# A change to a kernel

A Trainium2 kernel in raw Bass. Each change is traced through the code before it is run; then its result is given, and at the end why.

## The inputs

From the reference program:

~~~python
D_MODEL = 1024
BATCH = 1
SEQ = 512
DEPTH = 1
GRID_W = 64
CTX_LEN = 256
FF_HALF = 2816
F_GROUPS = 4
F_GROUP_DIM = 128
F_WIDTH = F_GROUPS * F_GROUP_DIM
M_HEADS = 4
M_HEAD_DIM = 256
M_WIDTH = M_HEADS * M_HEAD_DIM
CONV_K = 3
CHUNK = 128
N_ADA = 9
EPS = 1e-6
COL_F = 0
COL_Q = COL_F + F_WIDTH
COL_K = COL_Q + M_WIDTH
COL_V = COL_K + M_WIDTH
COL_O = COL_V + M_WIDTH
COL_GATES = COL_O + M_WIDTH
COL_BR = COL_GATES + 4 * M_HEADS
IN_WIDTH = COL_BR + 2 * D_MODEL
DN_HEADS = 8
DN_HEAD_DIM = 128
DN_DIM = DN_HEADS * DN_HEAD_DIM
DN_CHUNK = 64
CONV_WIDTH = 4
SGU_GROUPS = 8
SGU_GROUP_DIM = 128
SGU_DIM = SGU_GROUPS * SGU_GROUP_DIM
SGU_CHUNK = 128
N_GROUPS = 4
EXPERTS_PER_GROUP = 4
N_EXPERTS = N_GROUPS * EXPERTS_PER_GROUP
TOP_K_IN_GROUP = 2
EXPERT_FF = 256
DEEPNORM_ALPHA = (2.0 * DEPTH) ** 0.25
DEEPNORM_BETA = (8.0 * DEPTH) ** -0.25
LN_EPS = 1e-5
NORM_EPS = 1e-6
PROJ_SIZES = (3 * DN_DIM, DN_DIM, DN_HEADS, DN_HEADS, 2 * SGU_DIM, D_MODEL, D_MODEL)
def setup_inputs(seed=0):
    out = dict(first_inputs(seed))
    for name, value in second_inputs(seed + 1).items():
        if name != "x":
            out[name + "_2"] = value
    return out
def setup_inputs(seed=0):
    import zlib
    import numpy as np
    out = dict(_drawn_inputs(seed))
    spreads = {}
    factors = {'conv_b': 36.957,
     'head_g': 2.782,
     'sgu_ln_g_2': 5.486,
     'sgu_ln_b_2': 30.532,
     'router_group_b_2': 6.702,
     'router_expert_b_2': 29.398,
     'ln2_b_2': 2.851,
     'dn_norm_g_2': 2.803,
     'spatial_b_2': 2.76}
    for name, (base, spread) in spreads.items():
        noise = np.random.default_rng([zlib.crc32(name.encode()), seed]).standard_normal(out[name].shape)
        drawn = base * np.exp(spread * noise) if base else spread * noise
        out[name] = __import__('jax').numpy.asarray(drawn.astype(out[name].dtype))
    for name, factor in factors.items():
        out[name] = (out[name] * factor).astype(out[name].dtype)
    return out
~~~

## The kernel

This version passes the check below. Parts that the changes do not touch are left out, as marked.

~~~python
import numpy as np
import concourse.bass as bass
from concourse import mybir
F32 = mybir.dt.float32
F32R = mybir.dt.float32r
ALU = mybir.AluOpType
ACT = mybir.ActivationFunctionType
ds = bass.ds
P = 128
D = 1024
KT = D // P
T = 512
TC = 256
W = T + TC
# ... lines 15 to 18 left out
DH = 256
# ... lines 20 to 32 left out
ALPHA = 2.0 ** 0.25
# ... lines 34 to 39 left out
TMP = CONST + 4608
MAIN = TMP + 5 * W * 4 + 1024
# ... lines 42 to 58 left out
START = {}
_at = 0
for _n, _s, _f in STREAM:
    START[_n] = (_at, _at + _s)
# ... lines 63 to 66 left out
class Stage:
    def __init__(self, e, name):
        self.e, self.nc, self.name, self.used = e, e.nc, name, []
    def sem(self, name):
        s = self.nc.alloc_semaphore(f"{self.name}_{name}")
        self.used.append(s)
        return s
    def sb(self, name, shape, offset, dt=F32):
        size = int(np.prod(shape[1:])) * 4
        assert offset + size <= LIMIT, (self.name, name, offset + size - LIMIT)
        return self.nc.alloc_sbuf_tensor_at(f"{self.name}_{name}", shape, dt, offset=offset)
# ... lines 78 to 83 left out
def slots(eng, a, b, body, straight=False):
# ... lines 85 to 103 left out
    sp, e.loaded_upto = (e.loaded_upto, min(upto + 2, NSLOTS)), max(e.loaded_upto, min(upto + 2, NSLOTS))
# ... lines 105 to 132 left out
    e.nc.tensor.matmul(out, wh, xh, start=first, stop=False)
    e.nc.tensor.matmul(out, wh, xl, start=False, stop=False)
    return e.nc.tensor.matmul(out, wl, xh, start=False, stop=last)
def pe_feature_major(e, p, kt, ntile, xh, xl, ctx, between=None, ready=None):
    done = None
    order = [(n, k) for k in range(kt) for n in range(ntile)] if ready is not None else \
        [(n, k) for n in range(ntile) for k in range(kt)]
    for n, k in order:
# ... lines 141 to 145 left out
        done = three_pass(e, e.bank[2 * p + n][:, :], e.whi[p][:, at:at + P], e.wlo[p][:, at:at + P],
                          xh[:, k, 0:T], xl[:, k, 0:T], k == 0, k == kt - 1)
    if ctx:
        for n in range(ntile):
            for k in range(kt):
                at = (n * kt + k) * P
                done = three_pass(e, e.bank[4 + p][:, n * TC:(n + 1) * TC], e.whi[p][:, at:at + P],
                                  e.wlo[p][:, at:at + P], xh[:, k, T:W], xl[:, k, T:W], k == 0, k == kt - 1)
    return done
def pe_token_major(e, p, ncol, xh, xl, ctx):
    done = None
    for t in range(NCH + (NCC if ctx else 0)):
        bank = e.bank[2 * p + t // 2] if t < NCH else e.bank[4 + p]
        out = bank[:, (t % 2) * ncol:(t % 2 + 1) * ncol]
        for k in range(KT):
# ... lines 161 to 164 left out
            done = e.nc.tensor.matmul(out, xl[:, k, tok], e.whi[p][:, col], start=False, stop=k == KT - 1)
    return done
def parts_of(w):
    return [(slice(0, T), 0)] + ([(slice(T, W), 1)] if w == W else [])
NSTRIP = 4
SLOT = 2 * P
EARLY = 9
PER_STEP = 3
class Conditioning:
    def __init__(self, e):
        self.e, self.st = e, Stage(e, "cond")
        self.SC = self.st.sb("sc", [P, KT, 32], MAIN + 141312)
        self.PS = self.st.sb("ps", [P, 2], MAIN + 142336)
        self.ring = [self.st.sb(f"ring{r}", [P, KT * SLOT], MAIN + r * 8192) for r in range(PER_STEP)]
        self.part = [self.st.sb(f"part{r}", [P, SLOT], TMP + 4 * W * 4 + r * SLOT * 4) for r in range(4)]
        self.landed = [self.st.sem(f"landed{r}") for r in range(PER_STEP)]
        self.used, self.parted, self.turned, self.mixed, self.chain = (
            self.st.sem(n) for n in ("used", "parted", "turned", "mixed", "chain"))
        self.steps = (ADA * D // SLOT - EARLY) // PER_STEP
        assert EARLY + PER_STEP * self.steps == ADA * D // SLOT
# ... lines 185 to 249 left out
def prologue(e):
    st = Stage(e, "ada")
    nc = e.nc
    e.cond = cond = Conditioning(e)
    ring = [st.sb(f"w{r}", [P, KT * SLOT], MAIN + 24576 + r * 8192) for r in range(EARLY)]
# ... lines 255 to 258 left out
        st.sem(n) for n in ("params_in", "x_in", "used", "parted", "turned", "silu", "ones_set", "consts_set", "chain"))
    out = [e.bank[r // 2][:, (r % 2) * SLOT:(r % 2 + 1) * SLOT] for r in range(EARLY)]
    e.x0 = x
    e.rstd0, act_stats, dve_stats, pe_stats = rms_stats(e, st, W, x)
# ... lines 263 to 317 left out
def rms_stats(e, st, w, x):
    nc = e.nc
    sq = [st.sb(f"sq{r}", [P, w], TMP + r * W * 4) for r in range(2)]
    acc = st.sb("acc", [P, w], TMP + 2 * W * 4)
    rstd = st.sb("rstd", [P, w], TMP + 4 * W * 4)
    squared, summed, mean_ready, std_ready, rstd_ready = (
        st.sem(n) for n in ("squared", "summed", "mean_ready", "std_ready", "rstd_ready"))
    def act_part(act):
        for k in range(KT):
            if k >= 2:
                act.wait_ge(summed, k - 1)
            nc.scalar.activation(sq[k % 2][:, :], x[:, k, :], ACT.Square).then_inc(squared, 1)
        act.wait_ge(mean_ready, 1)
        for c, s in parts_of(w):
            last = nc.scalar.activation(acc[:, c], e.bank[6 + s][:, 0:c.stop - c.start], ACT.Sqrt,
                                        bias=e.eps[:, 0:1])
        last.then_inc(std_ready, 1)
    def dve_part(dve):
        for k in range(KT):
            dve.wait_ge(squared, k + 1)
            if k == 0:
                nc.vector.tensor_copy(acc[:, :], sq[0][:, :]).then_inc(summed, 1)
            else:
                dve.wait_ge(summed, k)
                nc.vector.tensor_tensor(acc[:, :], acc[:, :], sq[k % 2][:, :], ALU.add).then_inc(summed, 1)
        dve.wait_ge(std_ready, 1)
        nc.vector.reciprocal(rstd[:, :], acc[:, :]).then_inc(rstd_ready, 1)
        dve.wait_ge(rstd_ready, 1)
    def pe_part(pe):
        pe.wait_ge(summed, KT)
        for c, s in parts_of(w):
            last = nc.tensor.matmul(e.bank[6 + s][:, 0:c.stop - c.start], e.mean_ones[:, :], acc[:, c],
                                    start=True, stop=True)
        last.then_inc(mean_ready, 1)
    return rstd, act_part, dve_part, pe_part
class RunningSum:
    def __init__(self, e, st, w, squares):
        self.e, self.squares = e, squares
        if squares:
            self.sq = [st.sb(f"run_sq{r}", [P, w], TMP + r * W * 4) for r in range(2)]
            self.squared = st.sem("run_squared")
        self.acc = st.sb("run_acc", [P, w], TMP + 4 * W * 4)
        self.summed = st.sem("run_summed")
    def dve_start(self, dve):
        self.e.nc.vector.memset(self.acc[:, :], 0.0).then_inc(self.summed, 1)
    def act(self, act, y, i, p, g):
        if self.squares:
            act.wait_ge(self.e.acc_free, g + 1)
            self.e.nc.scalar.activation(self.sq[p][:, :], y, ACT.Square).then_inc(self.squared, 1)
    def dve(self, dve, y, i, p, g):
        if self.squares:
            dve.wait_ge(self.squared, i + 1)
        else:
            dve.wait_ge(self.e.acc_free, g + 1)
        dve.wait_ge(self.summed, i + 1)
# ... lines 373 to 392 stand in the diff
        nc, e = self.e.nc, self.e
# ... lines 394 to 481 stand in the diff
def ffn(e, name, up, down, w, htiles, uh, ul, y, hid_at, front=None, late_load=None, cond=None):
    st = Stage(e, name)
    nc = e.nc
    hh = st.sb("hh", [P, htiles, w], hid_at, F32R)
    hl = st.sb("hl", [P, htiles, w], hid_at + htiles * w * 4, F32R)
    sil = [st.sb(f"sil{r}", [P, w], TMP + r * W * 4) for r in range(2)]
    v = [st.sb(f"v{r}", [P, w], TMP + (2 + r) * W * 4) for r in range(2)]
    silu_ready, hi_ready, lo_ready, loaded = (st.sem(n) for n in ("silu_ready", "hi_ready", "lo_ready", "loaded"))
# ... lines 490 to 493 left out
    with nc.Block() as block:
        @block.sync
        def _(sp):
# ... lines 497 to 499 left out
            if cond is not None:
                for i in range(1, cond.steps + 1):
                    feed_sp(e, sp, (fed, fed + 1))
                    if i == 1:
                        sp.wait_ge(front.normed, KT)
# ... lines 505 to 515 left out
        def _(pe):
            if front is not None:
                front.pe(pe)
            for half in range(2):
                def up_slot(nm, i, p, g, ih, gh, ready=None):
                    pe_slot_begin(e, pe, g)
                    pe_feature_major(e, p, KT, 2, uh, ul, ctx, ready=ready).then_inc(e.slot_done, 1)
                g0, g1 = START[f"{up}{half}"]
                if front is not None and half == 0:
                    slots(pe, g0, g0 + 1, lambda *s: up_slot(*s, ready=lambda k: pe.wait_ge(front.lo_ready, k + 1)))
# ... lines 526 to 613 left out
class Product:
    def __init__(self, seg, pe_body, act_body=None, dve_body=None, ready=None, act_start=None, dve_start=None,
                 sp_start=None, sp_end=None, stages=(), straight=False):
        self.straight = straight
        self.seg, self.pe_body, self.act_body, self.dve_body, self.ready = seg, pe_body, act_body, dve_body, ready
        self.act_start, self.dve_start, self.sp_start, self.sp_end, self.stages = (
            act_start, dve_start, sp_start, sp_end, stages)
# ... lines 621 to 673 left out
        for st in r.stages:
            st.close()
def project_1(e, uh, ul, K, Q, V, XF, bias_tok, front, rows):
    st = Stage(e, "proj")
# ... lines 678 to 682 left out
    GR = rows.GR
# ... lines 684 to 688 left out
    with nc.Block() as block:
# ... lines 690 to 702 left out
        def _(pe):
# ... lines 704 to 718 left out
            x0, x1 = START["wxf"]
# ... lines 720 to 723 left out
        def _(act):
# ... lines 725 to 730 left out
            nc.scalar.activation(GR[:, T:W], e.bank[4 + g0 % 2][:, 0:TC], ACT.Identity,
                                 bias=e.params[:, at:at + 1]).then_inc(e.acc_free, 1)
            def features(dst, w, bias_at, conv_at, m0):
                def body(nm, i, p, g, ih, gh):
                    act.wait_ge(e.slot_done, g + 1)
                    for n in range(2):
                        last = nc.scalar.activation(raw[n][:, 0:T], e.bank[2 * p + n][:, :], ACT.Identity,
                                                    bias=column(bias_at, i, n))
# ... lines 739 to 756 left out
        def _(dve):
# ... lines 758 to 802 left out
            x0, x1 = START["wxf"]
# ... lines 804 to 816 left out
class Fourier:
    def __init__(self, e, XF, yh, yl, at, c_at, uh, ul):
        self.e, self.st, self.XF, self.yh, self.yl, self.uh, self.ul = e, Stage(e, "four"), XF, yh, yl, uh, ul
        sb = self.st.sb
        self.dft_t, self.dft_c = sb("dft_t", [P, 2, NCH, T], at), sb("dft_c", [P, 2, P], c_at)
        self.AB = sb("ab", [P, 2, 4, T], at + 16384)
        self.y = [sb(f"y{r}", [P, T], TMP + r * T * 4) for r in range(2)]
        self.const_in, self.ab_psum, self.ab_ready, self.y_psum, self.y_ready, self.hi_ready, self.lo_ready, self.u_in = (
            self.st.sem(n) for n in ("const_in", "ab_psum", "ab_ready", "y_psum", "y_ready", "hi_ready", "lo_ready",
                                     "u_in"))
        self.dft_in = [self.st.sem(f"dft_in{s}") for s in range(2)]
# ... lines 828 to 875 left out
class ScanRows:
    def __init__(self, e, GR, LF, B, RM, ZERO, MP, GC, AE):
        self.e, self.st = e, Stage(e, "rows")
        self.GR, self.LF, self.B, self.RM, self.ZERO, self.MP, self.GC, self.AE = GR, LF, B, RM, ZERO, MP, GC, AE
        self.pre_ready, self.abs_ready, self.exp_ready, self.ln_ready, self.rows_ready, self.col_psum, self.col_ready, \
            self.chain = (self.st.sem(n) for n in ("pre_ready", "abs_ready", "exp_ready", "ln_ready", "rows_ready",
                                                   "col_psum", "col_ready", "chain"))
        self.linked = 0
        self.cut = [[(slice(32 * d, 32 * d + MH), slice(c, c + P)) for c, _ in STEPS[d]] for d in range(2)]
# ... lines 885 to 903 left out
    def dve_sums(self, dve):
        nc, R, link = self.e.nc, 36, self.link
        GR, LF, B, RM, ZERO = self.GR, self.LF, self.B, self.RM, self.ZERO
# ... lines 907 to 917 left out
    def dve_step(self, dve, j):
        nc, link, walk = self.e.nc, self.link, self.walk
        GR, LF, B, RM, MP = self.GR, self.LF, self.B, self.RM, self.MP
# ... lines 921 to 931 left out
    def dve_rows(self, dve):
        B, RM = self.B, self.RM
# ... lines 934 to 938 left out
        for m, (rows, bank, at) in enumerate(((self.LF, 6, 0), (self.B, 6, n * R), (self.GR, 7, 0))):
# ... lines 940 to 951 left out
def scan(e, Q, K, V, C, S, HT, RM, LF, GC, AE, DEC, SEL, MASK, tnum_at, four):
    st = Stage(e, "scan")
    nc = e.nc
    NV = DH + 1
    R, NC = 36, NCH + NCC
# ... lines 957 to 968 left out
    RD = [st.sb(f"rd{r}", [P, 2, MH], tnum_at + 2 * 4128 + r * 32) for r in range(2)]
    sel_in, zeroed, dec_psum, dec_ready, turned, kept, bc_done, w1_done, wm_done, sw_done, kw_done, num_done, inter_done, aged, upd_done,         c_done, t_done, rd_done, h_first, h_scaled, h_again, chain = (
# ... lines 971 to 984 left out
    with nc.Block() as block:
# ... lines 986 to 1069 left out
        def _(act):
            def keep(n):
# ... lines 1072 to 1074 left out
                nc.scalar.activation(out, e.bank[2 + n % 4][:, :].rearrange("p (m c) -> p m c", c=P), ACT.Copy,
                                     scale=DH ** -0.5).then_inc(kept, 1)
            def weigh(g):
# ... lines 1078 to 1084 left out
                if upd[g]:
# ... lines 1086 to 1089 left out
                    for h in range(MH):
                        last = nc.scalar.activation(KW[g % 2][:, h, :].rearrange("p (t c) -> p t c", c=P),
                                                    K[:, 2 * h:2 * h + 2, c:c + P], ACT.Copy,
                                                    scale=WM[:, h, end:end + 1])
# ... lines 1094 to 1105 left out
            def settle(g):
# ... lines 1107 to 1109 left out
                for h in range(MH):
                    last = nc.scalar.activation(HT[:, ch, h * DH:(h + 1) * DH], TN[r][:, h, 0:DH], ACT.Copy,
                                                scale=RD[r][:, 1, h:h + 1])
# ... lines 1113 to 1149 left out
        def _(dve):
            done = [0]
# ... lines 1152 to 1222 left out
class TurnGate:
    def __init__(self, e, name, x, heads, rstd, gain, gate, oh, ol, factor=None):
        self.e, self.st, self.heads, self.wide, self.factor = e, Stage(e, name), heads, D // heads, factor
        self.x, self.rstd, self.gain, self.gate, self.oh, self.ol = x, rstd, gain, gate, oh, ol
        self.stats = self.st.sb("stats", [P, NCH, heads, 6], TMP)
        self.mv = self.st.sb("mv", [P, NCH * heads, 2], TMP + 1024)
        self.ms, self.sd = (self.st.sb(n, [P, NCH * heads], TMP + 1280 + m * 128) for m, n in enumerate(("ms", "sd")))
        self.v = [self.st.sb(f"v{b}", [P, T], TMP + 1536 + b * T * 4) for b in range(2)]
        self.chain, self.ms_ready, self.sd_ready, self.scaled, self.turned, self.v_ready, self.hi_ready, self.lo_ready = (
            self.st.sem(n) for n in ("chain", "ms_ready", "sd_ready", "scaled", "turned", "v_ready", "hi_ready",
                                     "lo_ready"))
    def dve_norm(self, dve):
        nc, done = self.e.nc, [0]
# ... lines 1236 to 1284 left out
    def dve(self, dve, i):
# ... lines 1286 to 1288 left out
        for n in range(2):
            dve.wait_ge(self.turned, 2 * i + n + 1)
            nc.vector.scalar_tensor_tensor(self.v[n][:, :], self.e.bank[6 + n][:, :], self.gain(i, n),
                                           tile2(self.gate, i, n), ALU.mult, ALU.mult).then_inc(self.v_ready, 1)
        for n in range(2):
            dve.wait_ge(self.hi_ready, 2 * i + n + 1)
            nc.vector.tensor_tensor(tile2(self.ol, i, n), self.v[n][:, :], tile2(self.oh, i, n).bitcast(F32),
                                    ALU.subtract).then_inc(self.lo_ready, 1)
def column_of(e, at, i, n):
    return e.params[:, at + 2 * i + n:at + 2 * i + n + 1] if isinstance(i, int) else e.params[:, ds(at + n + 2 * i, 1)]
def tile2(t, i, n):
    return t[:, 2 * i + n, :] if isinstance(i, int) else t[:, ds(n + 2 * i, 1), :].rearrange("p a w -> p (a w)")
def product_act(e, seg, xh, xl, out, func, bias=None, norm=None, norm_ready=None, **more):
    def pe_body(pe, p, i, ready):
        return pe_feature_major(e, p, KT, 2, xh, xl, False, between=norm and (lambda: norm.pe(pe, i)), ready=ready)
    def act_body(act, i, p, g):
# ... lines 1305 to 1307 left out
        for n in range(2):
            b = {} if bias is None else {"bias": column_of(e, PARAM_AT[bias], i, n)}
            last = e.nc.scalar.activation(tile2(out, i, n), e.bank[2 * p + n][:, :], func, **b)
        last.then_inc(e.acc_free, 1)
    def start(eng):
        eng.wait_ge(e.acc_free, norm_ready)
# ... lines 1314 to 1319 left out
    return Product(seg, pe_body, act_body, **more)
def product_gate(e, seg, kt, xh, xl, gate, ready=None):
    def dve_start(dve):
        dve.wait_ge(e.acc_free, START[seg][0])
    def dve_body(dve, i, p, g):
        dve.wait_ge(e.slot_done, g + 1)
        for n in range(2):
            t = tile2(gate, i, n)
            last = e.nc.vector.tensor_tensor(t, t, e.bank[2 * p + n][:, :], ALU.mult)
        last.then_inc(e.acc_free, 1)
    return Product(seg, lambda pe, p, i, ready: pe_feature_major(e, p, kt, 2, xh, xl, False, ready=ready),
                   dve_body=dve_body, dve_start=dve_start, ready=ready)
# ... lines 1332 to 1340 stand in the diff
    def act_body(act, i, p, g):
        if act_last is not None and i == last_slot:
# ... lines 1343 to 1370 stand in the diff
    running = RunningSum(e, st, T, squares)
    def sp_start(sp):
        sp.wait_ge(e.slot_done, res_after)
        sp.dma_start(res[:, :, :], res_src).then_inc(res_in, 16)
    def sp_end(sp):
        sp.wait_ge(res_in, 16)
    def act_body(act, i, p, g):
        for n in range(2):
            running.act(act, tile2(out, i, n), 2 * i + n, n, g)
# ... lines 1380 to 1384 left out
    def dve_body(dve, i, p, g):
        dve.wait_ge(e.slot_done, g + 1)
        for n in range(2):
            if squares:
                last = e.nc.vector.tensor_copy(tile2(out, i, n), e.bank[2 * p + n][:, :])
            else:
                last = e.nc.vector.scalar_tensor_tensor(tile2(out, i, n), tile2(res, i, n), ALPHA,
                                                        e.bank[2 * p + n][:, :], ALU.mult, ALU.add)
        last.then_inc(e.acc_free, 1)
        for n in range(2):
            running.dve(dve, tile2(out, i, n), 2 * i + n, n, g)
    return Product(seg, lambda pe, p, i, ready: pe_feature_major(e, p, KT, 2, xh, xl, False, ready=ready),
                   act_body=act_body, dve_body=dve_body, sp_start=sp_start, sp_end=sp_end, dve_start=dve_start,
                   ready=ready, stages=(st,)), running.acc
class DeltaRows:
    def __init__(self, e, GR, R, SEL, COL, GL, at):
        self.e, self.st, self.GR, self.R, self.SEL, self.COL, self.GL = e, Stage(e, "drows"), GR, R, SEL, COL, GL
        self.x, self.t1, self.t2, self.zero = (self.st.sb(n, [DNH, T], at + m * T * 4)
                                               for m, n in enumerate(("x", "t1", "t2", "zero")))
        self.ea = self.st.sb("ea", [DNH, 1], at + 4 * T * 4)
        self.sel_in, self.x_ready, self.abs_ready, self.exp_ready, self.ln_ready, self.beta_ready, self.g_ready, \
            self.kd_pre, self.rows_ready, self.col_psum, self.col_ready, self.gl_ready, self.chain = (
                self.st.sem(n) for n in ("sel_in", "x_ready", "abs_ready", "exp_ready", "ln_ready", "beta_ready",
                                         "g_ready", "kd_pre", "rows_ready", "col_psum", "col_ready", "gl_ready",
                                         "chain"))
# ... lines 1410 to 1430 left out
    def dve_rows(self, dve):
        nc, R, x, t1, zero = self.e.nc, self.R, self.x, self.t1, self.zero
        done = [0]
# ... lines 1434 to 1473 left out
def project_delta(e, xh, xl, QF, KF, KT_, VT, GR, RQ, CN, CK, front, rows, at, R, SEL, COL, GL, LMASK, DMASK, areas):
    st = Stage(e, "proj2")
# ... lines 1476 to 1480 left out
    con_done, tap_done, silu_done, spilled, turned, kept, squared, r2_done, rr_done, chain = (
        st.sem(n) for n in ("con_done", "tap_done", "silu_done", "spilled", "turned", "kept", "squared", "r2_done",
                            "rr_done", "chain"))
# ... lines 1484 to 1504 left out
    LM0, PB, KD, KBE, S, X1, XT1, QK1, QK2, N1, WT, VN = (
        halves(n, units) for n in ("lm0", "pb", "kd", "kbe", "s", "x1", "xt1", "qk1", "qk2", "n1", "wt", "vn"))
    N, X, XT, QK, LM = (N0, N1), (X0, X1), (XT0, XT1), (QK0, QK1, QK2), (LM0, LM1)
# ... lines 1508 to 1531 left out
    with nc.Block() as block:
# ... lines 1533 to 1545 left out
        def _(pool):
# ... lines 1547 to 1559 left out
            def scale(c, x):
                wait(pool, "o_psum", 2 * (c - 1) + x + 1)
                wait(pool, "v_psum", 2 * (c - 1) + x + 1)
                hh = slice(4 * x, 4 * x + 4)
                kt, vt = KT_[:, c, hh, :], VT[:, c, hh, :]
                for out, src, col in ((four(KD[x]), kt, COL[:, c, 3, hh]), (four(KBE[x]), kt, CK[:, c, hh]),
                                      (vt, vt, COL[:, c, 1, hh])):
                    last = nc.gpsimd.tensor_tensor(out, src, col.unsqueeze(2).to_broadcast([P, 4, P]), ALU.mult)
                last.then_inc(s["scaled"], 1)
# ... lines 1569 to 2008 left out
    st = Stage(e, "sguv")
# ... lines 2010 to 2014 left out
    ln_in, gelu_done, var_ready, std_ready, chain = (st.sem(n) for n in ("ln_in", "gelu_done", "var_ready", "std_ready",
                                                                        "chain"))
# ... lines 2017 to 2081 left out
    def __init__(self, e, VT, UG, WS, SB, gh, gl):
        self.e, self.st = e, Stage(e, "spat")
        self.VT, self.UG, self.WS, self.SB, self.gh, self.gl = VT, UG, WS, SB, gh, gl
        self.wm = self.st.sb("wm", [P, D // P, P], TMP)
        self.msk = self.st.sb("msk", [P, P], TMP + 4096)
        self.t = [self.st.sb(f"t{r}", [P, T], TMP + 4608 + r * T * 4) for r in range(2)]
        self.v = [self.st.sb(f"v{r}", [P, T], TMP + 4608 + (2 + r) * T * 4) for r in range(2)]
        self.ws_in, self.w_ready, self.mixed, self.t_ready, self.v_ready, self.hi_ready, self.lo_ready = (
            self.st.sem(n) for n in ("ws_in", "w_ready", "mixed", "t_ready", "v_ready", "hi_ready", "lo_ready"))
# ... lines 2091 to 2137 left out
    def __init__(self, e, yh, yl, X, XR, LN1, at):
        self.e, self.st, self.yh, self.yl, self.ready = e, Stage(e, "late"), yh, yl, None
        self.X, self.XR, self.LN1 = X, XR, LN1
        self.a, self.b = START["w_out2"]
        sb = self.st.sb
        self.hi, self.lo = (sb(n, [P, 2, T], TMP + 8192 + m * 4096, F32R) for m, n in enumerate(("xth", "xtl")))
        self.W, self.GW, self.BW = (sb(n, [P, KT, 32], at + m * 1024) for m, n in enumerate(("rw", "gw", "bw")))
        self.WH, self.WL = (sb(n, [P, KT, 32], at + (3 + m) * 1024, F32R) for m, n in enumerate(("rwh", "rwl")))
        self.CC, self.RB = sb("cc", [P, 2, 32], at + 5120), sb("rb", [P, 32], at + 5376)
        self.stats, self.mv = sb("stats", [P, NCH, 4, 6], at + 5504), sb("mv", [P, NCH, 2], at + 5888)
        self.sd, self.rs = sb("sd", [P, NCH], at + 5920), sb("rs", [P, NCH], at + 5952)
        self.MC = sb("mc", [P, NCH, 32], at + 5984)
        self.res_in, self.rw_in, self.ln_in, self.res_turned, self.res_rows, self.rwh_ready, self.rwl_ready, \
            self.gw_ready, self.const_psum, self.turned, self.hi_ready, self.lo_ready, self.routed, self.mv_ready, \
            self.sd_ready, self.chain, self.half_row, self.row_ready = (self.st.sem(n) for n in (
                "res_in", "rw_in", "ln_in", "res_turned", "res_rows", "rwh_ready", "rwl_ready", "gw_ready",
                "const_psum", "turned", "hi_ready", "lo_ready", "routed", "mv_ready", "sd_ready", "chain", "half_row",
                "row_ready"))
# ... lines 2156 to 2335 left out
class Grouping:
    def __init__(self, e, late, tok, dest, gsel):
        self.e, self.st, self.late = e, Stage(e, "route"), late
        self.tok, self.dest, self.gsel = tok, dest, gsel
        off = [TMP + 4096]
        def small(n, *dims):
            t = self.st.sb(n, [P] + list(dims), off[0])
            off[0] += (int(np.prod(dims)) * 4 + 31) // 32 * 32
            return t
        self.PRI, self.BASE0 = small("pri", 4), small("base0", 4)
        self.LG, self.EX, self.M1, self.EQ, self.MG, self.IN, self.TM, self.MA, self.MB, self.M2, self.ED, self.SM, \
            self.GP, self.W1, self.W2, self.CI = (small(n, NCH, c) for n, c in (
                ("lg", 32), ("ex", 4), ("m1", 1), ("eq", 4), ("mg", 4), ("in", 4), ("tm", 4), ("ma", 4), ("mb", 4),
                ("m2", 1), ("ed", 1), ("sm", 1), ("gp", 1), ("w1", 1), ("w2", 1), ("ci", 4)))
        self.TRI = self.st.sb("tri", [P, P], MAIN + 140032)
        self.PM, self.GT, self.IG = small("pm", NCH, 4), small("gt", NCH, 4), small("ig", NCH, 4 * EPG)
        self.D1 = small("d1", NCH, 1)
        self.NT, self.X1, self.X2, self.EE, self.EB, self.C0, self.DB = (
            small(n, 1, 4) for n in ("nt", "x1", "x2", "ee", "eb", "c0", "db"))
        self.LE, self.GB = small("le", 3, 3), small("gb", 3, 1)
        assert off[0] <= TMP + 8192
        self.const_in, self.e1_pre, self.e1_ready, self.e2_pre, self.e2_ready, self.mg_ready, self.count_psum, \
            self.dest_ready, self.rec_ready, self.gsel_ready, self.chain = (
                self.st.sem(n) for n in ("const_in", "e1_pre", "e1_ready", "e2_pre", "e2_ready", "mg_ready", "count_psum",
                                         "dest_ready", "rec_ready", "gsel_ready", "chain"))
        self.late_chain = self.st.sem("late_chain")
# ... lines 2362 to 2393 left out
    def dve(self, dve):
        e, nc = self.e, self.e.nc
        done = [0]
        V = nc.vector
# ... lines 2398 to 2466 left out
        V, done = self.e.nc.vector, [0]
# ... lines 2468 to 2477 left out
def moe(e, lead, late):
    nc = e.nc
    st = Stage(e, "moe")
# ... lines 2481 to 2518 left out
    with nc.Block() as block:
# ... lines 2520 to 2635 left out
        def _(act):
# ... lines 2637 to 2661 left out
            def root(b):
                r = b % 2
                act.wait_ge(mv_done, b + 1)
                nc.scalar.activation(sd[r][:, :], mv[r][:, 1:2], ACT.Sqrt, bias=e.eps[:, 1:2]).then_inc(sd_done, 1)
# ... lines 2666 to 2693 left out
        def _(dve):
# ... lines 2695 to 2708 left out
            def gate(x):
# ... lines 2710 to 2809 left out
    dram = {}
# ... lines 2811 to 2853 left out
        dram[n] = layout_stream(m, KT, 2)
# ... lines 2855 to 2901 left out
INTERNAL = [("h1", [P, KT, T]), ("uh_s", [P, KT, T]), ("ul_s", [P, KT, T]), ("xs", [NBLK * P, REC])]
def setup(nc, dram):
    e = Env()
    e.nc, e.dram, e.cleared = nc, dram, []
# ... lines 2906 to 2917 left out
    e.gs, e.gg = resident("gs", [P, 3, KT, 2]), resident("gg", [P, 3, KT, 2])
    e.ident, e.ones, e.mean_ones = (resident(n, [P, P]) for n in ("ident", "ones", "mean_ones"))
    e.one_col, e.eps = resident("one_col", [P, 1]), resident("eps", [P, 2])
    e.bank = [nc.alloc_psum_tensor(f"bank{b}", [P, 512], F32) for b in range(8)]
    e.w_landed = [nc.alloc_semaphore(f"w_landed{p}") for p in range(2)]
    e.w_hi, e.w_split, e.slot_done, e.acc_free = (
        nc.alloc_semaphore(n) for n in ("w_hi", "w_split", "slot_done", "acc_free"))
    return e
def program(nc, dram):
    e = setup(nc, dram)
# ... lines 2928 to 2941 stand in the diff
    RM, ZERO = at("RM", [36, W], 17408), nc.alloc_sbuf_tensor_at("ZERO", [36, P], F32, offset=TMP + 5 * W * 4)
    GC, DEC, MP = at("GC", [P, (NCH + NCC) * 36], 140416), at("DEC", [P, 2, 24], 141280), at("MP", [36, 8], 141504)
    AE = at("AE", [P, 2 * (NCH + NCC) * 36], 11264)
    rows = ScanRows(e, GR, LF, B, RM, ZERO, MP, GC, AE)
    project_1(e, uh, ul, K, Q, V, XF, bias_tok, n2, rows)
    SEL, MASK = at("SEL", [36, MH * P], 8192), at("MASK", [P, 2 * P], 10240)
    C = [at(f"C{n}", [P, 2, DH + 1], 24576 + n * 2080) for n in range(2 * MH)]
    S, HT = at("S", [P, NCH, MH, P], 41216), at("HT", [P, NCH, D], 58368)
    uh, ul = at("uh_r", [P, KT, T], 24576, F32R), at("ul_r", [P, KT, T], 40960, F32R)
    yfh, yfl = at("yfh", [P, 4, T], 107520, F32R), at("yfl", [P, 4, T], 115712, F32R)
    four = Fourier(e, XF, yfh, yfl, MAIN + 74752, MAIN + 20480, uh, ul)
# ... lines 2953 to 2955 left out
    yh, yl = at("yh", [P, KT, T], 24576, F32R), at("yl", [P, KT, T], 40960, F32R)
    Y1, XR = at("Y1", [P, KT, T], 91136), at("XR1", [P, KT, T], 107520)
    RS = at("RS", [P, NCH * MH], 57344)
    norm = TurnGate(e, "hn", HT, MH, RS, lambda i, n: column_of(e, PARAM_AT["head_g"], i, n), O, mh, ml)
    mixed, mixed_ready = product_gate_split(e, "w_mproj", mh, ml, GM, GF, yh, yl,
                                            ready=lambda pe, k: pe.wait_ge(norm.lo_ready, k + 1))
    out, acc = product_out(e, "w_out", yh, yl, Y1, XR, dram["h1"], START["w_four"][1], True, mixed_ready)
    products(e, [product_act(e, "wo", uh, ul, O, ACT.Sigmoid, "bo", act_start=norm.act_norm, dve_start=norm.dve_norm),
                 product_act(e, "wgf", uh, ul, GF, ACT.Sigmoid, "bgf", norm=norm, norm_ready=START["wo"][1],
                             straight=True),
# ... lines 2966 to 2976 stand in the diff
    R, SEL8 = at("R", [DNH, 4, T], 109056), at("SEL8", [DNH, DNH * P], 117248)
    LMASK, DMASK = at("LMASK", [P, 7 * P], 121344), at("DMASK", [P, 2 * P], 124928)
    COL, GL = at("COL", [P, NCH, 4, DNH], 125952), at("GL", [P, DNH, NCH], 126464)
    RQ, CN, CK = (at(n, [P, NCH, DNH], 126592 + m * 128) for m, n in enumerate(("RQ", "CN", "CK")))
    rows = DeltaRows(e, GR2, R, SEL8, COL, GL, MAIN + 126976)
    project_delta(e, xh, xl, QF, KF, KT_, VT, GR2, RQ, CN, CK, p3, rows, MAIN + 100352, R, SEL8, COL, GL, LMASK, DMASK,
                  (((MAIN + 98304, 5), (MAIN + 126976, 7)), ((MAIN, 16), (TMP, 8))))
    OT = VT[:, :, :, :].rearrange("p c h f -> p c (h f)")
    xh, xl = at("xh_r", [P, KT, T], 0, F32R), at("xl_r", [P, KT, T], 16384, F32R)
# ... lines 2986 to 2989 left out
    back_in = [back.sem(f"in{k}") for k in range(4)]
    def reload(sp):
        for k in range(4):
            kk = slice(2 * k, 2 * k + 2)
            for t, src in ((xh, "uh_s"), (xl, "ul_s")):
                sp.dma_start(t[:, kk, :].bitcast(F32), dram[src][:, kk, :]).then_inc(back_in[k], 16)
    def reloaded(eng, k):
        eng.wait_ge(back_in[k // 2], 32)
# ... lines 2998 to 3000 left out
    products(e, [product_act(e, "wz2", xh, xl, Z, ACT.Silu, sp_start=reload, sp_end=lambda sp: reloaded(sp, KT - 1),
                             ready=reloaded, stages=(back,), act_start=norm.act_norm, dve_start=norm.dve_norm),
                 product_act(e, "wgd2", xh, xl, GD, ACT.Sigmoid, norm=norm, norm_ready=START["wz2"][1],
                             straight=True),
                 product_gate(e, "w_dn", KT, mh, ml, GD,
                              ready=lambda pe, k: pe.wait_ge(norm.lo_ready, k + 1))])
    VT, LNP = at("VT", [P, NCH, D], 114688), at("LNP", [P, 2 * D], 65536)
    UG = at("UG", [P, KT, T], 32768)
    sgu_project(e, xh, xl, VT, LNP, UG)
    WS, SB = at("WS", [P, D // P, P], 73728), at("SB", [P, D // P, P], 77824)
# ... lines 3011 to 3013 left out
    yh, yl = at("y2h", [P, KT, T], 0, F32R), at("y2l", [P, KT, T], 16384, F32R)
    X, XR, LN1 = at("X2", [P, NCH, D], 114944), at("XR2", [P, KT, T], 65536), at("LN1", [P, 2 * D], 106688)
    late = OutRows(e, yh, yl, X, XR, LN1, MAIN + 131328)
    mixed, late.ready = product_gate_split(e, "w_sgu", gh, gl, GS, GD, yh, yl,
                                           ready=lambda pe, k: pe.wait_ge(space.lo_ready, k + 1),
# ... lines 3019 to 3026 left out
    dram = {n[:-5]: nc.dram_tensor(n, a.shape, F32, kind="ExternalInput").ap() for n, a in arrays.items()}
    for n, shape in INTERNAL:
        dram[n] = nc.dram_tensor(f"{n}_scratch", shape, F32, kind="Internal").ap()
# ... lines 3030 to 3033 left out
~~~

## The check

Each version is built for the chip and then run in the instruction-level simulator with its race detector on. The run must end, and the outputs must be finite and agree with the reference within bounds. A version can fail by a data race, a semaphore race, a deadlock, NaN or inf, wrong values, a read of memory that it has not written, or a refusal by the build. The simulator fills memory that was never written with NaN and refuses most reads of bytes that still belong to an earlier tile.

## Change 1, to the kernel above

~~~diff
--- before.py
+++ after.py
@@ -373,20 +373,30 @@
         self.e.nc.vector.tensor_tensor(self.acc[:, :], self.acc[:, :], self.sq[p][:, :] if self.squares else y, ALU.add
                                        ).then_inc(self.summed, 1)
 class NormFront:
-    def __init__(self, e, name, w, y, uh, ul, acc=None, post=None, pre=None, rstd=None, store=None):
+    def __init__(self, e, name, w, y, uh, ul, seg, acc=None, post=None, pre=None, rstd=None, store=None):
         self.e, self.st, self.w, self.y, self.uh, self.ul = e, Stage(e, name), w, y, uh, ul
-        self.acc, self.post, self.pre, self.store = acc, post, pre, store
-        self.t = [self.st.sb(f"t{r}", [P, w], TMP + r * W * 4) for r in range(2)]
+        self.acc, self.post, self.pre, self.store, self.rstd = acc, post, pre, store, rstd
         self.sq = [self.st.sb(f"sq{r}", [P, w], TMP + (2 + r) * W * 4) for r in range(2)]
-        self.ring = self.t + self.sq
-        self.r = rstd if rstd is not None else self.st.sb("r", [P, w], TMP + 4 * W * 4)
+        self.ring, self.other = 2 if w == W else 4, 2 - 2 * (START[seg][0] % 2)
         self.mean_ready, self.std_ready, self.rstd_ready, self.scaled, self.added, self.squared, self.sq_summed, \
-            self.normed, self.hi_ready, self.lo_ready, self.stored = (self.st.sem(n) for n in (
+            self.normed, self.hi_ready, self.lo_ready, self.kept, self.stored = (self.st.sem(n) for n in (
                 "mean_ready", "std_ready", "rstd_ready", "scaled", "added", "squared", "sq_summed", "normed",
-                "hi_ready", "lo_ready", "stored"))
+                "hi_ready", "lo_ready", "kept", "stored"))
+    def r(self, n, s):
+        if self.rstd is not None:
+            return self.rstd[:, slice(T, W) if s else slice(0, T)]
+        bank = self.e.bank[(4, 6)[n] + s]
+        return bank[:, 0:TC] if s else bank[:, :]
+    def t(self, k, s, n=0):
+        if s:
+            return self.e.bank[((2 - self.other, 3 - self.other), (4, 5))[n][k % 2]][:, 0:TC]
+        return self.e.bank[(self.other, self.other + 1, 5, 7)[k % self.ring]][:, :]
     def sp(self, sp):
         if self.store is not None:
-            sp.wait_ge(self.added, KT)
+            if self.pre is None:
+                sp.wait_ge(self.kept, KT)
+            else:
+                sp.wait_ge(self.added, KT)
             sp.dma_start(self.store, self.y[:, :, 0:T]).then_inc(self.stored, 16)
             sp.wait_ge(self.stored, 16)
     def pe(self, pe):
@@ -394,88 +404,96 @@
         if self.post is None:
             return
         for c, s in parts_of(self.w):
-            last = nc.tensor.matmul(e.bank[6 + s][:, 0:c.stop - c.start], e.mean_ones[:, :], self.acc[:, c],
-                                    start=True, stop=True)
+            last = nc.tensor.matmul(self.r(0, s), e.mean_ones[:, :], self.acc[:, c], start=True, stop=True)
         last.then_inc(self.mean_ready, 1)
         if self.pre is not None:
             pe.wait_ge(self.std_ready, 1)
             for k in range(KT):
                 pe.wait_ge(self.squared, k + 1)
                 for c, s in parts_of(self.w):
-                    last = nc.tensor.matmul(e.bank[6 + s][:, 0:c.stop - c.start], e.mean_ones[:, :],
-                                            self.sq[k % 2][:, c], start=k == 0, stop=k == KT - 1)
+                    last = nc.tensor.matmul(self.r(1, s), e.mean_ones[:, :], self.sq[k % 2][:, c], start=k == 0,
+                                            stop=k == KT - 1)
                 last.then_inc(self.sq_summed, 1)
     def act(self, act):
         nc, e = self.e.nc, self.e
-        def root():
+        def root(n):
             for c, s in parts_of(self.w):
-                last = nc.scalar.activation(self.r[:, c], e.bank[6 + s][:, 0:c.stop - c.start], ACT.Sqrt,
-                                            bias=e.eps[:, 0:1])
+                last = nc.scalar.activation(self.r(n, s), self.r(n, s), ACT.Sqrt, bias=e.eps[:, 0:1])
             last.then_inc(self.std_ready, 1)
         if self.post is not None:
             act.wait_ge(self.mean_ready, 1)
-            root()
+            root(0)
             for k in range(KT):
                 act.wait_ge(self.added, k + 1)
                 if self.pre is None:
-                    nc.scalar.activation(self.uh[:, k, :], self.y[:, k, :], ACT.Copy).then_inc(self.hi_ready, 1)
+                    nc.scalar.activation(self.uh[:, k, :], self.t(k, 0), ACT.Copy).then_inc(self.hi_ready, 1)
+                    nc.scalar.activation(self.y[:, k, :], self.t(k, 0), ACT.Copy).then_inc(self.kept, 1)
                 else:
                     if k >= 2:
                         act.wait_ge(self.sq_summed, k - 1)
                     nc.scalar.activation(self.sq[k % 2][:, :], self.y[:, k, :], ACT.Square).then_inc(self.squared, 1)
             if self.pre is not None:
                 act.wait_ge(self.sq_summed, KT)
-                root()
+                root(1)
         if self.pre is not None:
             for k in range(KT):
                 act.wait_ge(self.normed, k + 1)
                 for c, s in parts_of(self.w):
-                    last = nc.scalar.activation(self.uh[:, k, c], self.ring[k % 4][:, c], ACT.Identity,
+                    last = nc.scalar.activation(self.uh[:, k, c], self.t(k, s, 1), ACT.Identity,
                                                 bias=e.mods[:, 3 * self.pre * KT + k, s:s + 1])
                 last.then_inc(self.hi_ready, 1)
     def dve(self, dve):
-        nc, e, y, t = self.e.nc, self.e, self.y, self.t
-        def scale(k, gain, j, done, t):
+        nc, e, y = self.e.nc, self.e, self.y
+        def scale(k, gain, j, done, n):
             for c, s in parts_of(self.w):
-                last = nc.vector.scalar_tensor_tensor(t[k % len(t)][:, c], y[:, k, c], gain[:, j, k, s:s + 1], self.r[:, c],
+                last = nc.vector.scalar_tensor_tensor(self.t(k, s, n), y[:, k, c], gain[:, j, k, s:s + 1], self.r(n, s),
                                                       ALU.mult, ALU.mult)
             last.then_inc(done, 1)
         def invert(n):
-            dve.wait_ge(self.std_ready, n)
-            nc.vector.reciprocal(self.r[:, :], self.r[:, :]).then_inc(self.rstd_ready, 1)
-            dve.wait_ge(self.rstd_ready, n)
+            dve.wait_ge(self.std_ready, n + 1)
+            for c, s in parts_of(self.w):
+                last = nc.vector.reciprocal(self.r(n, s), self.r(n, s))
+            last.then_inc(self.rstd_ready, 1)
+            dve.wait_ge(self.rstd_ready, n + 1)
         if self.post is not None:
             j, res = self.post
-            invert(1)
-            scale(0, e.gg, j, self.scaled, t)
+            invert(0)
+            scale(0, e.gg, j, self.scaled, 0)
             for k in range(KT):
                 if k + 1 < KT:
                     if k:
                         dve.wait_ge(self.added, k)
-                    scale(k + 1, e.gg, j, self.scaled, t)
+                    if self.pre is None and k >= 3:
+                        dve.wait_ge(self.kept, k - 2)
+                        dve.wait_ge(self.lo_ready, k - 2)
+                    scale(k + 1, e.gg, j, self.scaled, 0)
                 dve.wait_ge(self.scaled, k + 1)
-                nc.vector.tensor_tensor(y[:, k, :], t[k % 2][:, :], res[:, k, :], ALU.add).then_inc(self.added, 1)
+                for c, s in parts_of(self.w):
+                    out = self.t(k, s) if self.pre is None else y[:, k, c]
+                    last = nc.vector.tensor_tensor(out, self.t(k, s), res[:, k, c], ALU.add)
+                last.then_inc(self.added, 1)
                 if self.pre is None and k:
                     self.lo_of_out(dve, k - 1)
             if self.pre is None:
                 self.lo_of_out(dve, KT - 1)
             else:
-                invert(2)
+                invert(1)
         if self.pre is not None:
-            ring = self.ring
-            scale(0, e.gs, self.pre, self.normed, ring)
+            scale(0, e.gs, self.pre, self.normed, 1)
             for k in range(KT):
                 if k + 1 < KT:
-                    scale(k + 1, e.gs, self.pre, self.normed, ring)
+                    if k + 1 >= self.ring:
+                        dve.wait_ge(self.lo_ready, k + 2 - self.ring)
+                    scale(k + 1, e.gs, self.pre, self.normed, 1)
                 dve.wait_ge(self.hi_ready, k + 1)
                 for c, s in parts_of(self.w):
-                    last = nc.vector.scalar_tensor_tensor(self.ul[:, k, c], ring[k % 4][:, c],
+                    last = nc.vector.scalar_tensor_tensor(self.ul[:, k, c], self.t(k, s, 1),
                                                           e.mods[:, 3 * self.pre * KT + k, s:s + 1],
                                                           self.uh[:, k, c].bitcast(F32), ALU.add, ALU.subtract)
                 last.then_inc(self.lo_ready, 1)
     def lo_of_out(self, dve, k):
         dve.wait_ge(self.hi_ready, k + 1)
-        self.e.nc.vector.tensor_tensor(self.ul[:, k, :], self.y[:, k, :], self.uh[:, k, :].bitcast(F32), ALU.subtract
+        self.e.nc.vector.tensor_tensor(self.ul[:, k, :], self.t(k, 0), self.uh[:, k, :].bitcast(F32), ALU.subtract
                                        ).then_inc(self.lo_ready, 1)
 def tile_at(t, i):
     return t[:, i, :] if isinstance(i, int) else t[:, ds(i, 1), :].rearrange("p a w -> p (a w)")
@@ -1332,9 +1350,7 @@
 def product_gate_split(e, seg, xh, xl, gate, other, yh, yl, ready=None, pe_last=None, act_last=None):
     st = Stage(e, seg + "_s")
     nc = e.nc
-    t = [st.sb(f"t{r}", [P, T], TMP + r * T * 4) for r in range(2)]
-    v = [st.sb(f"v{r}", [P, T], TMP + (2 + r) * T * 4) for r in range(2)]
-    v_ready, hi_ready, lo_ready = (st.sem(n) for n in ("v_ready", "hi_ready", "lo_ready"))
+    t_ready, v_ready, hi_ready = (st.sem(n) for n in ("t_ready", "v_ready", "hi_ready"))
     def dve_start(dve):
         dve.wait_ge(e.acc_free, START[seg][0])
     last_slot = START[seg][1] - START[seg][0] - 1
@@ -1343,28 +1359,29 @@
             act_last(act)
         act.wait_ge(v_ready, 1 + i)
         for n in range(2):
-            last = nc.scalar.activation(tile2(yh, i, n), v[n][:, :], ACT.Copy)
+            last = nc.scalar.activation(tile2(yh, i, n), e.bank[2 * p + n][:, :], ACT.Copy)
         last.then_inc(hi_ready, 1)
     def dve_body(dve, i, p, g):
         dve.wait_ge(e.slot_done, g + 1)
+        acc = [e.bank[2 * p + n][:, :] for n in range(2)]
         for n in range(2):
-            last = nc.vector.tensor_tensor(t[n][:, :], tile2(gate, i, n), e.bank[2 * p + n][:, :], ALU.mult)
-        last.then_inc(e.acc_free, 1)
-        dve.wait_ge(e.acc_free, g + 1)
+            last = nc.vector.tensor_tensor(acc[n], acc[n], tile2(gate, i, n), ALU.mult)
+        last.then_inc(t_ready, 1)
+        dve.wait_ge(t_ready, 1 + i)
         for n in range(2):
-            last = nc.vector.tensor_tensor(v[n][:, :], t[n][:, :], tile2(other, i, n), ALU.add)
+            last = nc.vector.tensor_tensor(acc[n], acc[n], tile2(other, i, n), ALU.add)
         last.then_inc(v_ready, 1)
         dve.wait_ge(hi_ready, 1 + i)
         for n in range(2):
-            last = nc.vector.tensor_tensor(tile2(yl, i, n), v[n][:, :], tile2(yh, i, n).bitcast(F32), ALU.subtract)
-        last.then_inc(lo_ready, 1)
+            last = nc.vector.tensor_tensor(tile2(yl, i, n), acc[n], tile2(yh, i, n).bitcast(F32), ALU.subtract)
+        last.then_inc(e.acc_free, 1)
     def pe_body(pe, p, i, ready):
         if pe_last is not None and i == last_slot:
             pe_last(pe)
         return pe_feature_major(e, p, KT, 2, xh, xl, False, ready=ready)
     run = Product(seg, pe_body, act_body=act_body, dve_body=dve_body, dve_start=dve_start, ready=ready, stages=(st,),
                   straight=pe_last is not None)
-    return run, lambda eng, k: eng.wait_ge(lo_ready, k // 2 + 1)
+    return run, lambda eng, k: eng.wait_ge(e.acc_free, START[seg][0] + k // 2 + 1)
 def product_out(e, seg, xh, xl, out, res, res_src, res_after, squares, ready):
     st = Stage(e, seg)
     res_in = st.sem("res_in")
@@ -2928,14 +2945,14 @@
     prologue(e)
     uh = nc.alloc_sbuf_tensor_at("uh_a", [P, KT, W], F32R, offset=MAIN + 24576)
     ul = nc.alloc_sbuf_tensor_at("ul_a", [P, KT, W], F32R, offset=MAIN + 49152)
-    n1 = NormFront(e, "n1", W, e.x0, uh, ul, pre=0, rstd=e.rstd0)
+    n1 = NormFront(e, "n1", W, e.x0, uh, ul, "gu_a0", pre=0, rstd=e.rstd0)
     y = nc.alloc_sbuf_tensor_at("y_a", [P, KT, W], F32, offset=MAIN)
     xr = nc.alloc_sbuf_tensor_at("xr", [P, KT, W], F32, offset=MAIN + 24576)
     acc = ffn(e, "fa", "gu_a", "dn_a", W, HTILES, uh, ul, y, MAIN + 73728, front=n1, late_load=(xr, dram["x"]),
               cond=e.cond)
     at = lambda n, shape, off, dt=F32: nc.alloc_sbuf_tensor_at(n, shape, dt, offset=MAIN + off)
     uh, ul = at("uh_m", [P, KT, W], 24576, F32R), at("ul_m", [P, KT, W], 49152, F32R)
-    n2 = NormFront(e, "n2", W, y, uh, ul, acc=acc, post=(0, xr), pre=1, store=dram["h1"])
+    n2 = NormFront(e, "n2", W, y, uh, ul, "gates", acc=acc, post=(0, xr), pre=1, store=dram["h1"])
     K, V, Q = at("K", [P, KT, W], 74752), at("V", [P, NCH + NCC, D + MH], 99328), at("Q", [P, KT, T], 124032)
     XF, bias_tok, GR = at("XF", [P, NCH, 512], 0), at("bias_tok", [P, D + 512], 8192), at("GR", [P, W], 14336)
     B, LF = at("B", [36, W], 20480), nc.alloc_sbuf_tensor_at("LF", [36, W], F32, offset=TMP + 4 * W * 4)
@@ -2966,11 +2983,11 @@
                  product_act(e, "wgm", uh, ul, GM, ACT.Sigmoid, "bgm"),
                  product_gate(e, "w_four", 4, yfh, yfl, GF), mixed, out])
     uh, ul = at("uh_b", [P, KT, T], 0, F32R), at("ul_b", [P, KT, T], 16384, F32R)
-    n3 = NormFront(e, "n3", T, Y1, uh, ul, acc=acc, post=(1, XR), pre=2)
+    n3 = NormFront(e, "n3", T, Y1, uh, ul, "gu_b0", acc=acc, post=(1, XR), pre=2)
     Y2 = at("Y2", [P, KT, T], 107520)
     acc = ffn(e, "fb", "gu_b", "dn_b", T, HTILES, uh, ul, Y2, MAIN + 32768, front=n3)
     xh, xl = at("xh", [P, KT, T], 0, F32R), at("xl", [P, KT, T], 16384, F32R)
-    p3 = NormFront(e, "p3", T, Y2, xh, xl, acc=acc, post=(2, Y1), store=dram["h1"])
+    p3 = NormFront(e, "p3", T, Y2, xh, xl, "gates2", acc=acc, post=(2, Y1), store=dram["h1"])
     QF, KF = at("QF", [P, DNH, T], 32768), at("KF", [P, DNH, T], 49152)
     VT, KT_ = at("VTD", [P, NCH, DNH, P], 65536), at("KTD", [P, NCH, DNH, P], 81920)
     GR2 = at("GR2", [P, T], 98304)
~~~

### Trace

1. Hunks in order:
- `NormFront.__init__` gains `seg`, drops the SBUF `t` and `r` tiles, and sets `ring`, `other` and the `kept` semaphore.
- New `r(n, s)` gives banks 4/5 or 6/7, or the passed rstd. New `t(k, s, n)` gives PSUM tiles.
- `sp` waits on `kept` when `pre` is None.
- `pe`, `act` and `dve` move their statistics and scaled tiles into those banks, and ring waits are added.
- `lo_of_out` reads `self.t(k, 0)` in place of `self.y`.
- `product_gate_split` drops its `t`/`v` tiles and works in place in `e.bank[2*p+n]`. `lo_ready` goes, `t_ready` comes, and `acc_free` moves to the last operation.
- The four constructor calls pass `gu_a0`, `gates`, `gu_b0` and `gates2`.

2. Bank map. If the first slot has p=0, `other` is 2: main tiles sit in banks 2, 3 (for w=T also 5, 7), and slot 0 accumulates in 0, 1. If p=1, `other` is 0 and the sets swap. For w=W and n=0, context tiles use `2 - other, 3 - other`, the first slot's own banks. Does slot 0 write them too early? PE waits `front.lo_ready` k+1 in ffn, and the first lo follows every n=0 addition. That closes it for ffn. A context tile is 256 fp32 and a main tile 512, so each fits one 2 KiB bank.

3. Operand legality. The Trainium skill's PSUM page allows VectorE only one PSUM tensor input.
- `scale` takes y from SBUF and r from PSUM, or the passed rstd from SBUF.
- The addition takes t from PSUM and res from SBUF.
- The pre-path lo takes t and uh.
- The gate takes acc times gate, then acc plus other, then acc minus yh.
Each has at most one PSUM tensor input, and every PSUM write is fp32. The new operands are legal.

4. n1 has `post` None and an SBUF rstd. `scale(0)` and `scale(1)` go to ring positions 0 and 1. At k=1, `scale(2)` waits `lo_ready >= 1`, so tile 0 has been read by ACT (the hi that lo waited on) and by DVE. At k=6, `scale(7)` waits `lo_ready >= 6`, which covers index 5. The last trip has no scale. ACT reads tile k+1 while DVE reads tile k, in the other bank of each pair. Context tiles alternate between banks 4 and 5. In ffn the context matmuls into bank `4 + p` come after all main k, so after `lo_ready` 8. No overlap remains.

5. n2 first phase: mean in 4, 5; `root(0)` in place; `invert(0)` waits `std_ready >= 1`. Squares accumulate in 6, 7 by PE while DVE uses 0 to 5. `scale(k+1)` waits `added >= k`, so index k-1 is free. Second phase: `root(1)` runs after `sq_summed` 8 and `invert(1)` waits `std_ready` 2. Banks 4, 5 are then reused for context tiles, after the last use of r(0). The gates body on PE is left out, so its order of context matmuls against bank `4 + p` cannot be read here; no verdict is drawn from it.

6. n3, w=T, ring 4: tiles in `other`, `other+1`, 5, 7; r(0) in 4; r(1) in 6. In the second phase `scale(4)` at k=3 waits `lo_ready >= 1` and `scale(7)` at k=6 waits `lo_ready >= 4`, exactly the indices being overwritten. No bank is shared between r and t. The order holds.

7. p3, `pre` None, ring 4. At k=3, `scale(4)` waits `kept >= 1` and `lo_ready >= 1`; lo 0 and lo 1 have already been issued. At k=6, `scale(7)` waits for 4 of each; lo 0 to 4 have been issued. No deadlock arises. `y[:, k]` is read by `scale(k)` before ACT rewrites it, since ACT waits `added >= k+1`. The store waits `kept` 8.

8. Still p3: are the readers of one tile ordered with each other? ACT issues `activation(self.uh[:, k, :], self.t(k, 0), ACT.Copy)` with `hi_ready`, then `activation(self.y[:, k, :], self.t(k, 0), ACT.Copy)` with `kept`. DVE's `lo_of_out` waits only `self.hi_ready, k + 1` and then reads `self.t(k, 0)`. Nothing puts `kept` k+1 before that read, nor that read before the second copy. Before the change the lo read came from `y` in SBUF, so no bank was involved.

9. Run the last trip: k=7, `t(7, 0)` is bank 7. After `added` reaches 8, ACT copies uh[7] (512 columns) while DVE does `lo_of_out(6)`. `hi_ready` reaches 8, and at once ACT starts the y[7] copy from bank 7 while DVE starts `lo_of_out(7)` from bank 7, on the same 128 partitions. The skill's PSUM page says ScalarE-read with VectorE-read on one bank and quadrant collides, reads against reads included. In middle trips DVE has a scale and an addition first, so overlap is only possible there; on the last trip it is the likely timing. Nothing excludes it on any schedule.

10. `product_gate_split`: DVE multiplies in place and waits `t_ready >= 1+i`, adds, and `v_ready` lets ACT copy. DVE waits `hi_ready >= 1+i` before it reads the banks again, so ACT and DVE never meet there. PE reuses the banks only after `acc_free`, now incremented on the final subtraction. Readers wait `acc_free >= START[seg][0] + k//2 + 1`, the count after slot k//2, incremented by DVE once per slot. yl is written by that instruction, and yh precedes it through `hi_ready`. No cycle appears: the subtraction needs ACT, which needs `v_ready` and, where `act_last` is given, runs that first in the last slot, as PE runs `pe_last` before that slot's matmuls.

11. Weighing: arithmetic, ring counts and semaphores all hold up in the printed lines. The one uncovered pair is the p3 `kept` copy against `lo_of_out`, both in one PSUM bank with no wait between them. Because both are reads, a check that ignores read pairs would let it through and the values would be right. The forecast is a PSUM bank conflict, with a sizeable chance that the run passes.

Verdict before the run: it fails with a data race (chance of passing: 45 in 100).

### Result

The version failed with a data race.

~~~text
PsumBankConflict: PSUM bank conflict (core 0): DVE READ(bank0) and the earlier Activation READ(bank0) both use PSUM bank 0, partitions 0-31, and nothing orders them: the earlier instruction is Activation instruction #464 and engine DVE is only synchronized with Activation instructions through #463.
Prior Instruction I-12888 : ACT Activation out=[dt.float32@Y2_9018_set:[[4096, 128], [1, 512]]] in=[dt.float32@bank0_set:[[512, 128], [1, 512]], 0, 1, 0] func=ActivationFunctionType.Copy  update:S[p3_kept]++1
Current Instruction I-13546 : DVE TensorTensor wait:S[p3_hi_ready]>=1 out=[dt.float32r@xl_10421_set:[[4096, 128], [1, 512]]] in=[dt.float32@bank0_set:[[512, 128], [1, 512]], dt.float32@xh_10420_set:[[4096, 128], [1, 512]]] op=AluOpType.subtract  update:S[p3_lo_ready]++1
~~~

## Trying a fix

Step 8 found it. `I-12888`, Activation #464, is the `Y2` copy that increments `p3_kept`; `I-13546` is `lo_of_out(0)`, whose `p3_hi_ready` >= 1 reaches only #463. Both read bank 0. `lo_of_out` has to wait for `kept` k+1 too.

~~~diff
--- before.py
+++ after.py
@@ -494,4 +494,5 @@
     def lo_of_out(self, dve, k):
         dve.wait_ge(self.hi_ready, k + 1)
+        dve.wait_ge(self.kept, k + 1)
         self.e.nc.vector.tensor_tensor(self.ul[:, k, :], self.t(k, 0), self.uh[:, k, :].bitcast(F32), ALU.subtract
                                        ).then_inc(self.lo_ready, 1)
~~~

Each low-part read now follows both ACT copies of its tile, and `lo_ready` k+1 also implies `kept` k+1 for later users of the bank. ACT issues the second copy after `added` k+1, which DVE has already issued, so no cycle arises. No semaphore or space is added. The remaining risk is a later fault that this stop hid, mainly the left-out bodies around `gates2` and the second `product_gate_split` with `late`. Chance of passing: 74 in 100.

The patched version passed the check.

The run confirms that waiting for `kept` k+1 in `lo_of_out` orders the two readers and that no fault was hidden behind the first one; the patched version was not run on a chip. The patch cures the fault. It gives up only the overlap of the `y` copy with the low-part read of the same tile, which the bank rule forbids. The PSUM tiles stay. The forecast's risk at `gates2` and `late` rested on left-out lines.

## Why change 1 failed

The deciding rule, from the message and the Trainium skill's PSUM page, is that two engines that use one bank and quadrant must be ordered, reads included. Before the change the addition wrote `self.y` in SBUF, and the high-part copy and the low-part read took it from there, where two readers need no order. The ACT copy into `self.y`, which is one half of the reported pair, is new with the change.

On a chip. The result would be harmed if the reads overlap: the page measured `PSUM_COLLISION` and wrong data for overlapping ScalarE and VectorE reads. Whether they overlap here was not run.

The trace in hindsight. Steps 8 and 9 decided it: step 8 found the pair that nothing orders, step 9 applied the bank rule. Step 9 worked through k=7 in bank 7 as the likely overlap; the report is k=0 in bank 0, and it rests on missing order, not timing. Step 2's "That closes it for ffn" closes a case that does not arise: n=0 context tiles occur only in `n2`, since `n1` has no `post` and `n3` has w=T. Step 5 rested on left-out lines for `gates`; the patched version keeps those banks and passes, which settles it in the simulator only. Step 11's doubt about a check that ignores read pairs is settled: this one reports them.

To carry over. When a change moves a tile from SBUF to PSUM, check that any two accesses to one bank and quadrant by different engines are ordered in one direction or the other, reads against reads included. A wait for the producer of the data does not order two readers with each other.
